# A change to a kernel

A Trainium2 kernel in Tile for eight cores. Each change is traced through the code before it is run; then its result is given, and at the end why.

## The inputs

From the reference program:

~~~python
D_MODEL = 1024
BATCH = 1
SEQ = 2048
DEPTH = 1
CHUNK = 64
Q_BLOCK = 2 * CHUNK
N_META = 16
HEAD_DIM = 64
SB_HEADS = 8
SB_WIDTH = SB_HEADS * HEAD_DIM
LRU_WIDTH = D_MODEL - SB_WIDTH
LRU_BLOCKS = 8
LRU_BLOCK_DIM = LRU_WIDTH // LRU_BLOCKS
LRU_C = 8.0
LRU_CONV = 4
D_FF = 2816
FFN_CONV = 3
IN_COLS = 3 * SB_WIDTH + 2 * LRU_WIDTH
EPS = 1e-6
kernel_name = "hymba_stickbreak_rglru_convffn"
_drawn_inputs = setup_float32
def setup_float32(seed: int = 0) -> dict:
    key = jax.random.key(0)
    ks = jax.random.split(key, 24)
    f32 = jnp.float32
    def nrm(k, shape, scale):
        return jax.random.normal(k, shape, f32) * scale
    a8 = jax.random.uniform(ks[12], (DEPTH, LRU_WIDTH), f32, 0.9, 0.999)
    a_base = a8 ** (1.0 / LRU_C)
    lru_lambda = jnp.log(a_base) - jnp.log1p(-a_base)
    return {
        "x": nrm(ks[0], (BATCH, SEQ, D_MODEL), 1.0),
        "meta_tokens": nrm(ks[1], (N_META, D_MODEL), 1.0),
        "norm1_g": 1.0 + nrm(ks[2], (DEPTH, D_MODEL), 0.01),
        "w_in": nrm(ks[3], (DEPTH, D_MODEL, IN_COLS), D_MODEL ** -0.5),
        "q_norm_g": 1.0 + nrm(ks[4], (DEPTH, HEAD_DIM), 0.01),
        "k_norm_g": 1.0 + nrm(ks[5], (DEPTH, HEAD_DIM), 0.01),
        "conv_w": nrm(ks[6], (DEPTH, LRU_CONV, LRU_WIDTH), LRU_CONV ** -0.5),
        "conv_b": nrm(ks[7], (DEPTH, LRU_WIDTH), 0.01),
        "w_rg_a": nrm(ks[8], (DEPTH, LRU_BLOCKS, LRU_BLOCK_DIM, LRU_BLOCK_DIM), LRU_BLOCK_DIM ** -0.5),
        "b_rg_a": nrm(ks[9], (DEPTH, LRU_WIDTH), 0.01),
        "w_rg_i": nrm(ks[10], (DEPTH, LRU_BLOCKS, LRU_BLOCK_DIM, LRU_BLOCK_DIM), LRU_BLOCK_DIM ** -0.5),
        "b_rg_i": nrm(ks[11], (DEPTH, LRU_WIDTH), 0.01),
        "lru_lambda": lru_lambda,
        "w_out": nrm(ks[13], (DEPTH, D_MODEL, D_MODEL), D_MODEL ** -0.5),
        "norm2_g": 1.0 + nrm(ks[14], (DEPTH, D_MODEL), 0.01),
        "w_ffn_in": nrm(ks[15], (DEPTH, D_MODEL, 2 * D_FF), D_MODEL ** -0.5),
        "ffn_conv_w": nrm(ks[16], (DEPTH, FFN_CONV, 2 * D_FF), FFN_CONV ** -0.5),
        "ffn_conv_b": nrm(ks[17], (DEPTH, 2 * D_FF), 0.01),
        "w_ffn_out": nrm(ks[18], (DEPTH, D_FF, D_MODEL), D_FF ** -0.5),
    }
def setup_float32(seed=0):
    import zlib
    import numpy as np
    out = dict(_drawn_inputs(seed))
    spreads = {}
    factors = {'norm1_g': 8.0,
     'q_norm_g': 51.186,
     'k_norm_g': 45.778,
     'b_rg_a': 47.665,
     'b_rg_i': 37.288,
     'norm2_g': 41.292,
     'ffn_conv_b': 40.565,
     'conv_b': 7.113}
    for name, (base, spread) in spreads.items():
        noise = np.random.default_rng([zlib.crc32(name.encode()), seed]).standard_normal(out[name].shape)
        drawn = base * np.exp(spread * noise) if base else spread * noise
        out[name] = __import__('jax').numpy.asarray(drawn.astype(out[name].dtype))
    for name, factor in factors.items():
        out[name] = (out[name] * factor).astype(out[name].dtype)
    return out
def setup_inputs():
    return {k: jnp.asarray(v).astype(jnp.bfloat16) for k, v in setup_float32(0).items()}
~~~

## The kernel

This version passes the check below.

~~~python
import heapq
import concourse.bass as bass
import concourse.tile as tile
from concourse import mybir
from concourse.libnrt import PhysicalAddress, get_dma_mask_from_physical, logical_to_physical_core_id
F32 = mybir.dt.float32
BF = mybir.dt.bfloat16
AF = mybir.ActivationFunctionType
OP = mybir.AluOpType
RG = [list(range(8))]
EPS = 1e-6
ALL = ("core_a", "core_b", "hbm")
NB = 17
FIRST = 1040
NFF = 22
def input_shard_spec():
    return {
        "conv_w": (None, None, ALL),
        "conv_b": (None, ALL),
        "w_rg_a": (None, ALL, None, None),
        "b_rg_a": (None, ALL),
        "w_rg_i": (None, ALL, None, None),
        "b_rg_i": (None, ALL),
        "lru_lambda": (None, ALL),
    }
class Bank:
    def __init__(self):
        self.t, self.eng = 0.0, None
class Slots:
    def __init__(self, tiles, banks=None):
        self.tiles = tiles
        self.free = list(range(len(tiles)))
        self.banks = banks or [None] * len(tiles)
class Op:
    def __init__(self, eng, dur, fn, deps, prio, lat, acq, n, use):
        self.eng, self.dur, self.fn, self.prio, self.lat, self.acq, self.n = eng, dur, fn, prio, lat, acq, n
        self.deps = [d for d in deps if d is not None]
        self.use = use
        self.succ = []
        self.rel = []
        self.tile = self.slot = None
        self.nrel = 0
        self.t0 = self.t1 = None
class Gate:
    def __init__(self, slots, op):
        self.slots, self.op = slots, op
class Sched:
    X = 0.11
    BIAS = 1.0
    WAIT = 1.2
    def __init__(self):
        self.ops = []
        self.marks = {}
    def add(self, eng, dur, fn, deps=(), prio=0, lat=0.0, acq=None, rel=(), use=()):
        o = Op(eng, dur, fn, deps, prio, lat, acq, len(self.ops), use)
        self.ops.append(o)
        for a in rel:
            if a is not None:
                a.nrel += 1
                o.rel.append(a)
        return o
    def flex(self, durs, fn, *args, **kw):
        o = self.add("*", durs, None, *args, **kw)
        o.fn = lambda: fn(o.eng)
        return o
    def at(self, t):
        return self.add(None, t, None)
    def run(self):
        for o in self.ops:
            o.left = len(o.deps)
            o.ready = 0.0
            for d in o.deps:
                d.succ.append(o)
        ev = []
        engs = {}
        cnt = [0]
        def push(t, kind, o):
            cnt[0] += 1
            heapq.heappush(ev, (t, cnt[0], kind, o))
        def avail(o, t):
            if o.eng is None:
                push(t + o.dur, "done", o)
                return
            for i, e in enumerate(o.dur if isinstance(o.dur, dict) else (o.eng,)):
                engs.setdefault(e, [0.0, [], e])
                heapq.heappush(engs[e][1], (o.prio, o.n, o))
        def backlog(o, e, t):
            if not isinstance(o.dur, dict):
                return True
            first = next(iter(o.dur))
            if e[2] == first:
                return True
            f = engs[first]
            w = max(0.0, f[0] - t)
            for _, _, q in f[1]:
                if q is not o and q.t0 is None and (q.prio, q.n) < (o.prio, o.n):
                    w += q.dur if not isinstance(q.dur, dict) else q.dur[first]
            return w + o.dur[first] > self.BIAS * o.dur[e[2]] + self.WAIT
        def take(o, e, t):
            bs = [b for b in (u.slot[0].banks[u.slot[1]] for u in o.use) if b]
            if any(b.eng != e and b.t > t + 1e-9 for b in bs):
                return False
            if o.acq is not None:
                for p in o.acq if isinstance(o.acq, (list, tuple)) else [o.acq]:
                    if isinstance(p, Gate):
                        if p.op.t1 is None or p.op.t1 > t:
                            continue
                        p = p.slots
                    ok = [i for i in p.free if not p.banks[i] or p.banks[i].eng == e or p.banks[i].t <= t + 1e-9]
                    if ok:
                        p.free.remove(ok[0])
                        o.slot = (p, ok[0])
                        o.tile = p.tiles[ok[0]]
                        if p.banks[ok[0]]:
                            bs.append(p.banks[ok[0]])
                        break
                else:
                    return False
            d = o.dur[e] if isinstance(o.dur, dict) else o.dur
            for b in bs:
                b.t, b.eng = max(b.t, t + d), e
            return True
        for o in self.ops:
            if not o.left:
                push(0.0, "avail", o)
        order = []
        while ev:
            t = ev[0][0]
            while ev and ev[0][0] <= t + 1e-9:
                _, _, kind, o = heapq.heappop(ev)
                if kind == "avail":
                    avail(o, t)
                elif kind == "done":
                    for a in o.rel:
                        a.nrel -= 1
                        if a.nrel == 0:
                            a.slot[0].free.append(a.slot[1])
                    for s in o.succ:
                        s.left -= 1
                        s.ready = max(s.ready, t + (0.05 if s.eng == o.eng else self.X) + o.lat)
                        if s.left == 0:
                            push(max(t, s.ready), "avail", s)
            for e in engs.values():
                if e[0] > t + 1e-9 or not e[1]:
                    continue
                skipped = []
                while e[1]:
                    x = heapq.heappop(e[1])
                    o = x[2]
                    if o.t0 is not None:
                        continue
                    if backlog(o, e, t) and take(o, e[2], t):
                        if isinstance(o.dur, dict):
                            o.eng, o.dur = e[2], o.dur[e[2]]
                        o.t0, o.t1 = t, t + o.dur
                        e[0] = o.t1
                        order.append(o)
                        push(o.t1, "done", o)
                        push(o.t1, "wake", None)
                        break
                    skipped.append(x)
                for x in skipped:
                    heapq.heappush(e[1], x)
        stuck = [o for o in self.ops if o.eng is not None and o.t0 is None]
        assert not stuck, f"{len(stuck)} operations were never started"
        return order
def pe_t(cols):
    return cols / 2050.0 + 0.03
def act_t(n, psum=True, ptr=0):
    return n / 1200.0 + (0.051 if psum else 0.093) + 0.093 * ptr
def dve_t(n, c=1.0):
    return n * c / 960.0 + 0.07
def pool_t(n):
    return n * 2.56 / 1200.0 + 0.13
def kernel(tc, ins, outs):
    nc = tc.nc
    out = outs[0]
    V, S, G, PE, Q = nc.vector, nc.scalar, nc.gpsimd, nc.tensor, nc.sync
    x, meta, w_in = ins["x"], ins["meta_tokens"], ins["w_in"]
    pid = nc.partition_id()
    pools = []
    def pool(name, bufs=1, space=None):
        cm = tc.tile_pool(name=name, bufs=bufs, **({"space": space} if space else {}))
        p = cm.__enter__()
        pools.append(cm)
        return p
    cst = pool("cst")
    ar = pool("ar")
    off = [0]
    def arena(shape, dt, name, bufs=1):
        n = 1
        for v in shape[1:]:
            n *= v
        n = (n * (4 if dt == F32 else 2) + 31) // 32 * 32
        o = off[0]
        off[0] += n * bufs
        if bufs == 1:
            return lambda: ar.tile(shape, dt, name=name, tag=name, bufs=1, offset=o)
        return lambda: [ar.tile(shape, dt, name=f"{name}{i}", tag=f"{name}{i}", bufs=1, offset=o + i * n)
                        for i in range(bufs)]
    a_xT = arena([128, 8, NB * 128], BF, "xT")
    a_wg = arena([128, 8, 320], BF, "wg")
    a_par_r = arena([44, 5, 128], BF, "par_r")
    a_gq_b = arena([128, 2, 64], BF, "gq_b")
    a_g1r = arena([8, 128], BF, "g1r")
    a_st = arena([128, 8], F32, "st", 4)
    a_rr = arena([128, 3], F32, "rr", 4)
    a_jg = arena([128, 128], BF, "jg")
    a_jk = arena([128, 128], BF, "jk")
    a_pk = arena([128, 6, 64], BF, "pk", 4)
    a_kn = arena([128, 64], F32, "kn", 4)
    size0 = off[0]
    off[0] = 0
    a_r, a_a, a_th, a_u = [arena([128, FIRST], F32, n) for n in ("r", "a", "th", "u")]
    a_xcb, a_ii, a_b, a_yb, a_gy, a_h = [arena([128, FIRST], BF, n) for n in ("xcb", "ii", "b", "yb", "gy", "h")]
    off[0] = 0
    a_hT = arena([128, 8, 130], F32, "hT")
    a_hb, a_sq, a_hn = [arena([128, 8, 130], BF, n) for n in ("hb", "sq", "hn")]
    a_r2 = arena([128, 130], F32, "r2")
    a_A = arena([128, NFF, 128], BF, "A")
    a_t0, a_t1 = [arena([128, 128], F32, n, 4) for n in ("t0", "t1")]
    a_sg, a_ug = [arena([128, 128], F32, n, 3) for n in ("sg", "ug")]
    a_fo = arena([128, 1024], BF, "fo")
    a_w2 = arena([128, 2, 512], BF, "w2", 11)
    off[0] = max(off[0], size0)
    evo = off[0]
    a_T = arena([128, 3, NB * 128], BF, "T")
    a_P = arena([128, 513], F32, "P", 4)
    off[0] = evo
    a_EV = arena([128, 8, 1024], BF, "EV")
    mmp = pool("mm", 1, bass.MemoryType.PSUM)
    def banks(n):
        return [Bank() for _ in range(n)]
    mm = Slots([mmp.tile([128, 512], F32, name=f"mm{i}") for i in range(3)], banks(3))
    zs = Slots([mmp.tile([128, 512], F32, name=f"z{i}") for i in range(2)], banks(2))
    WTt = [mmp.tile([128, 512], F32, name=f"WT{i}") for i in range(2)]
    wbanks = banks(2)
    wts = Slots([t[:].bitcast(BF) for t in WTt], wbanks)
    O4 = mmp.tile([128, 4, 64], F32, name="O4")
    os_ = Slots([O4[:, i, :] for i in range(4)], banks(1) * 4)
    wg = a_wg()
    xT = a_xT()
    g1r = a_g1r()
    lam = cst.tile([128, 1], BF, name="lam")
    with nc.allow_non_contiguous_dma(reason="small per-channel parameters"):
        for hf in range(2):
            G.dma_start(out=lam[64 * hf:64 * hf + 64, :], in_=ins["lru_lambda"][0:1, :].rearrange("o c -> c o"))
    G.dma_start(out=g1r[:], in_=ins["norm1_g"][0, :].rearrange("(k p) -> k p", p=128))
    for i in range(5):
        S.dma_start(out=wg[:, :, i * 64:(i + 1) * 64],
                    in_=w_in[0, :, bass.ds(pid * 64 + i * 512, 64)].rearrange("(k p) c -> p k c", p=128))
    V.memset(xT[:, :, 0:112], 0.0)
    Q.dma_start_transpose(out=xT[:, :, 112:128], in_=meta[:, :])
    w1 = cst.tile([128, 8, 5632], BF, name="w1")
    for a, b in ((0, 256), (256, 512), (512, 1024), (1024, 1536), (1536, 2048)):
        Q.dma_start_transpose(out=xT[:, :, 128 + a:128 + b], in_=x[0, a:b, :])
        if a >= 1024:
            k = (a - 1024) // 128
            Q.dma_start(out=w1[:, k:k + 4, 1792:2816], in_=x[0, a:b, :].rearrange("(b p) d -> p b d", p=128))
    gq_b = a_gq_b()
    G.dma_start(out=gq_b[:, 0, :], in_=ins["q_norm_g"][0:1, :].to_broadcast([128, 64]))
    G.dma_start(out=gq_b[:, 1, :], in_=ins["k_norm_g"][0:1, :].to_broadcast([128, 64]))
    ident = cst.tile([128, 128], BF, name="ident")
    G.memset(ident[:], 1.0)
    G.affine_select(out=ident[:], in_=ident[:], compare_op=OP.is_equal, fill=0.0, base=0,
                    pattern=[[-1, 128]], channel_multiplier=1)
    maskneg = cst.tile([128, 128], BF, name="maskneg")
    G.memset(maskneg[:], 0.0)
    G.affine_select(out=maskneg[:], in_=maskneg[:], compare_op=OP.is_gt, fill=-1e30, base=0,
                    pattern=[[-1, 128]], channel_multiplier=1)
    onesb = cst.tile([128, 128], BF, name="onesb")
    V.memset(onesb[:], 1.0)
    mhalf = cst.tile([128, 3], F32, name="mhalf")
    V.memset(mhalf[:], -0.5)
    identm = cst.tile([128, 128], BF, name="identm")
    V.tensor_scalar(out=identm[:], in0=ident[:], scalar1=1.0 / 1024, scalar2=None, op0=OP.mult)
    epsb = cst.tile([128, 1], F32, name="epsb")
    V.memset(epsb[:], EPS)
    par_r = a_par_r()
    V.memset(par_r[:], 0.0)
    lp_b = cst.tile([128, 8], BF, name="lp_b")
    wa_b = cst.tile([128, 2, 128], BF, name="wa_b")
    V.memset(wa_b[:], 0.0)
    with nc.allow_non_contiguous_dma(reason="small per-channel parameters"):
        G.dma_start(out=lp_b[0:64, 0:4], in_=ins["conv_w"][0].rearrange("t c -> c t"))
        for n, nm in enumerate(("conv_b", "b_rg_a", "b_rg_i")):
            G.dma_start(out=lp_b[0:64, 4 + n:5 + n], in_=ins[nm][0:1, :].rearrange("o c -> c o"))
        for n, nm in enumerate(("w_rg_a", "w_rg_i")):
            G.dma_start(out=wa_b[0:64, n, 0:64], in_=ins[nm][0, 0])
    for t in range(3):
        Q.dma_start(out=par_r[:, t, :], in_=ins["ffn_conv_w"][0, t, :].rearrange("(k p) -> k p", p=128))
    Q.dma_start(out=par_r[:, 3, :], in_=ins["ffn_conv_b"][0, :].rearrange("(k p) -> k p", p=128))
    Q.dma_start(out=par_r[0:8, 4, :], in_=ins["norm2_g"][0, :].rearrange("(k p) -> k p", p=128))
    wo = cst.tile([128, 8, 1024], BF, name="wo")
    pre = nc.dram_tensor("pre", [16, 2, 1024], BF)
    XH = cst.tile([128, 1024], BF, name="XH")
    XO = [cst.tile([128, 1024], BF, name=f"XO{h}") for h in range(2)]
    V.memset(XH[:], 0.0)
    Q.dma_start(out=pre[0, :, :], in_=meta[14:16, :])
    Q.dma_start(out=pre[1:16, :, :], in_=x[0].rearrange("(s p) d -> s p d", p=128)[0:15, 126:128, :])
    for hf in range(2):
        Q.dma_start(out=wo[hf * 64:hf * 64 + 64, :, :],
                    in_=ins["w_out"][0, hf * 512:hf * 512 + 512, :].rearrange("(r p) d -> p r d", p=64))
    for h in range(2):
        Q.dma_start(out=XH[2 * h:2 * h + 2, :], in_=pre[bass.ds(pid + 8 * h, 1), :, :].rearrange("o t d -> (o t) d"))
        Q.dma_start(out=XO[h][:], in_=x[0, bass.ds(pid * 128 + 1024 * h, 128), :])
    wf = ins["w_ffn_in"][0].rearrange("(k p) c -> p k c", p=128)
    def load_w1(q):
        c0, c1 = (0, 768, 1408, 2048)[q], (768, 1408, 2048, 2816)[q]
        for s in range(2):
            Q.dma_start(out=w1[:, :, s * 2816 + c0:s * 2816 + c1], in_=wf[:, :, s * 2816 + c0:s * 2816 + c1])
    sp8 = cst.tile([128, 3], F32, name="sp8")
    S.activation(out=sp8[:, 0:1], in_=lam[:], func=AF.Softplus, scale=-1.0)
    S.activation(out=sp8[:, 1:2], in_=sp8[:, 0:1], func=AF.Copy, scale=-8.0)
    S.activation(out=sp8[:, 2:3], in_=sp8[:, 0:1], func=AF.Copy, scale=-16.0)
    S.activation(out=sp8[:, 0:1], in_=sp8[:, 0:1], func=AF.Copy, scale=8.0)
    warm = cst.tile([128, 1], F32, name="warm")
    S.activation(out=warm[:], in_=sp8[:, 0:1], func=AF.Sigmoid)
    load_w1(0)
    load_w1(1)
    g1_ps = wts.tiles[0][:, 0:8]
    PE.transpose(g1_ps, g1r[:], ident[0:8, 0:8])
    g1 = cst.tile([128, 8], F32, name="g1")
    V.tensor_copy(out=g1[:], in_=g1_ps)
    gqk = cst.tile([128, 64], F32, name="gqk")
    V.tensor_tensor(out=gqk[:], in0=gq_b[:, 0, :], in1=gq_b[:, 1, :], op=OP.mult)
    for k in range(8):
        V.tensor_scalar(out=wg[:, k, :], in0=wg[:, k, :], scalar1=g1[:, k:k + 1], scalar2=None, op0=OP.mult)
    T = a_T()
    VV = cst.tile([128, NB, 64], BF, name="VV")
    SB = [cst.tile([128, 8, 130], BF, name=f"SB{h}") for h in range(2)]
    RV = [cst.tile([128, 8, 130], BF, name=f"RV{h}") for h in range(2)]
    BBt = [cst.tile([128, 513], F32, name=f"BB{i}") for i in range(3)]
    for t in BBt:
        V.memset(t[:, 512:513], 1.0)
    BBs = Slots(BBt)
    Ps = Slots(a_P())
    ws_ = Slots([cst.tile([128, 512], BF, name=f"wq{i}") for i in range(3)])
    wss = Slots([cst.tile([128, 4, 128], BF, name=f"wqs{i}") for i in range(3)])
    OBt = [cst.tile([128, 128], BF, name=f"OB{i}") for i in range(2)]
    for t in OBt:
        V.memset(t[:], 0.0)
    OBs = Slots(OBt)
    par = cst.tile([128, 5, 44], F32, name="par")
    lp = cst.tile([128, 8], F32, name="lp")
    dcv = cst.tile([128, 2, 4, 128], BF, name="dcv")
    dsh = cst.tile([128, 2, 128], BF, name="dsh")
    sc = Sched()
    ENG = {"DVE": V, "POOL": G}
    def copy(e, o, i):
        if e == "ACT":
            S.copy(out=o, in_=i)
        else:
            ENG[e].tensor_copy(out=o, in_=i)
    add, at, flex = sc.add, sc.at, sc.flex
    T_W = at(10.5)
    T_P = at(22.0)
    T_par = at(36.0)
    T_x = {b: at((10.5, 10.5, 10.5, 10.5, 10.5, 14.5, 14.5, 14.5, 14.5, 18.0, 18.0, 18.0, 18.0, 25.0, 25.0, 25.0,
                  25.0)[b]) for b in range(NB)}
    T_n = {b: at(21.5 if b < 13 else 28.5) for b in range(9, NB)}
    T_w1 = [at(45.5), at(53.0)]
    T_wo = at(36.0)
    def f_lp():
        V.tensor_copy(out=lp_b[64:128, 0:7], in_=lp_b[0:64, 0:7])
        V.tensor_copy(out=wa_b[64:128, :, 64:128], in_=wa_b[0:64, :, 0:64])
        V.tensor_copy(out=lp[:, 0:7], in_=lp_b[:, 0:7])
        V.memset(dcv[:], 0.0)
        V.memset(dsh[:], 0.0)
        for q in range(2):
            for k in range(4):
                V.tensor_scalar(out=dcv[0:64, q, k, 64 * q:64 * q + 64], in0=ident[0:64, 0:64], scalar1=lp[0:64, k:k + 1],
                                scalar2=None, op0=OP.mult)
            V.tensor_copy(out=dsh[64:128, q, 64 * q:64 * q + 64], in_=ident[64:128, 64:128])
    o_lp = add("DVE", 2.0, f_lp, [T_P], prio=180)
    o_sp = None
    o_pt = add("PE", 0.3, lambda: [PE.transpose(o_pt.tile[:, 44 * t:44 * t + 44], par_r[:, t, :], ident[0:44, 0:44])
                                   for t in range(5)], [T_par], prio=180, acq=wts)
    o_par = add("DVE", 0.3, lambda: V.tensor_copy(out=par[:], in_=o_pt.tile[:, 0:220].rearrange("p (t c) -> p t c", t=5)),
                [o_pt], prio=180, rel=[o_pt], use=[o_pt])
    sts, rrs, pks, kns = [Slots(a()) for a in (a_st, a_rr, a_pk, a_kn)]
    jg, jk = a_jg(), a_jk()
    jx = [RV[h][:].rearrange("p s c -> p (s c)")[:, 0:1024] for h in range(2)]
    def xn(b):
        return w1[:, b - 9, 1792:2816]
    done_T, done_V, sq_ops = {}, {}, []
    def stage_a(b):
        p = 100 + b
        bs = slice(b * 128, b * 128 + 128)
        def f_mm():
            gr = mmo.tile
            for k in range(8 if b <= 8 else 0):
                PE.matmul(gr[:, 0:128], lhsT=xT[:, k, bs], rhs=xT[:, k, bs], start=(k == 0), stop=(k == 7))
            for k in range(8):
                PE.matmul(gr[:, 128:448], lhsT=xT[:, k, bs], rhs=wg[:, k, :], start=(k == 0), stop=(k == 7))
        mmo = add("PE", pe_t(3584 if b <= 8 else 2560), f_mm, [T_W, T_x[b]], prio=p, acq=mm)
        def pp(a, e):
            return mmo.tile[:, 128 + a:128 + e]
        def f_ss(e):
            if b <= 8:
                V.scalar_tensor_tensor(out=jg[:], in0=mmo.tile[:, 0:128], scalar=1.0, in1=identm[:], op0=OP.mult,
                                       op1=OP.mult, accum_out=so.tile[:, 0:1])
            elif e == "ACT":
                S.activation(out=jx[0], in_=xn(b), func=AF.Square, scale=1.0 / 32, accum_out=so.tile[:, 0:1])
            else:
                V.scalar_tensor_tensor(out=jx[1], in0=xn(b), scalar=1.0 / 1024, in1=xn(b), op0=OP.mult,
                                       op1=OP.mult, accum_out=so.tile[:, 0:1])
        if b <= 8:
            so = flex({"DVE": dve_t(128)}, f_ss, [mmo], prio=p, acq=sts, use=[mmo])
        else:
            so = flex({"ACT": 1.05, "DVE": dve_t(1024)}, f_ss, [T_n[b]], prio=p - 1, acq=sts)
            sq_ops.append(so)
        so2 = add("DVE", 0.07, lambda: V.tensor_scalar(out=so.tile[:, 4:5], in0=so.tile[:, 0:1], scalar1=EPS,
                                                       scalar2=None, op0=OP.add), [so], prio=p)
        def f_sq():
            S.activation(out=jk[:, 0:64], in_=pp(0, 64), func=AF.Square, scale=0.125, accum_out=so.tile[:, 1:2])
            S.activation(out=jk[:, 64:128], in_=pp(64, 128), func=AF.Square, scale=0.125,
                         accum_out=so.tile[:, 2:3])
        sq = add("ACT", 0.4, f_sq, [so, mmo], prio=p, use=[mmo])
        s3 = add("DVE", 0.07, lambda: V.scalar_tensor_tensor(
            out=so.tile[:, 5:7], in0=so.tile[:, 4:5].to_broadcast([128, 2]), scalar=EPS, in1=so.tile[:, 1:3],
            op0=OP.mult, op1=OP.add), [so2, sq], prio=p)
        rr = add("POOL", 0.85, lambda: G.tensor_tensor(out=rr.tile[:], in0=so.tile[:, 4:7], in1=mhalf[:], op=OP.pow),
                 [s3], prio=p, acq=rrs, rel=[so])
        kn = add("DVE", dve_t(64) + 0.06, lambda: V.scalar_tensor_tensor(
            out=kn.tile[:], in0=pp(64, 128), scalar=rr.tile[:, 2:3], in1=gqk[:], op0=OP.mult, op1=OP.mult),
            [rr], prio=p, acq=kns, use=[mmo])
        kh = add("DVE", 0.1, lambda: V.tensor_copy(out=kh.tile[:, 0, :], in_=kn.tile[:]), [kn], prio=p, acq=pks)
        kl = add("POOL", 0.28, lambda: G.tensor_tensor(out=kh.tile[:, 1, :], in0=kn.tile[:], in1=kh.tile[:, 0, :],
                                                       op=OP.subtract), [kh], prio=p, rel=[kn])
        qo = add("ACT", 0.5, lambda: [
            S.activation(out=kh.tile[:, 2:4, :], in_=pp(0, 64).unsqueeze(1).to_broadcast([128, 2, 64]),
                         func=AF.Copy, scale=rr.tile[:, 1:2]),
            S.activation(out=kh.tile[:, 4:6, :], in_=pp(192, 320), func=AF.Copy, scale=rr.tile[:, 0:1])],
            [rr, kh], prio=p, use=[mmo])
        vo = add("DVE", dve_t(64) + 0.06, lambda: V.tensor_scalar(
            out=VV[:, b, :], in0=pp(128, 192), scalar1=rr.tile[:, 0:1], scalar2=None, op0=OP.mult), [rr], prio=p, use=[mmo])
        fin = add(None, 0.0, None, [qo, vo], rel=[mmo, rr])
        tp = add("PE", pe_t(384), lambda: [PE.transpose(tp.tile[:, i * 128:i * 128 + 128],
                                                        kh.tile[:, 2 * i:2 * i + 2, :], ident[:]) for i in range(3)],
                 [kl, qo], prio=p, acq=wts, rel=[kh])
        done_T[b] = flex({"ACT": act_t(384), "DVE": dve_t(384)},
                         lambda e: copy(e, T[:, :, bs], tp.tile[:, 0:384].rearrange("p (i c) -> p i c", i=3)), [tp], use=[tp], prio=p, rel=[tp])
        done_V[b] = vo
    sb_done = [[], []]
    last = {}
    def attention(j, p):
        chunks = []
        hi = j
        while hi >= 0:
            lo = max(0, hi - 3)
            chunks.append((lo, hi))
            hi = lo - 1
        prev = {"sc": None, "av": None, "o": None}
        for lo, hi in chunks:
            chunk(j, lo, hi, p, prev)
        o, av = prev["o"], prev["av"]
        ob = flex({"ACT": act_t(64), "DVE": dve_t(64)}, lambda e: copy(e, ob.tile[:, 0:64], o.tile), [av], prio=p, acq=OBs,
                  rel=[o], use=[o])
        ot = add("PE", pe_t(128), lambda: PE.transpose(ot.tile[:, 0:128], ob.tile[:], ident[:]), [ob], prio=p, acq=wts,
                 rel=[ob])
        def f_sb(e):
            if j > 0:
                copy(e, SB[(j - 1) // 8][0:64, (j - 1) % 8, 2:130], ot.tile[0:64, 0:128])
            if j < 16:
                copy(e, SB[j // 8][0:64, j % 8, 0:2], ot.tile[0:64, 126:128])
        sb = flex({"ACT": 0.3, "DVE": 0.3}, f_sb, [ot], prio=p, rel=[ot], use=[ot])
        sc.marks[f"att{j}"] = sb
        if j <= 8:
            sb_done[0].append(sb)
        sb_done[1].append(sb)
    def chunk(j, lo, hi, p, prev):
        nb = hi - lo + 1
        c0, c1 = lo * 128, (hi + 1) * 128
        s0 = 112 if (lo == 0 and j > 0) else c0
        n = c1 - s0
        f0 = 512 - n
        diag = hi == j
        def f_qk():
            z = qk.tile
            PE.matmul(z[:, 0:nb * 128], lhsT=T[:, 1, j * 128:j * 128 + 128], rhs=T[:, 0, c0:c1], start=True,
                      stop=not diag)
            if diag:
                PE.matmul(z[:, (nb - 1) * 128:nb * 128], lhsT=ident[:], rhs=maskneg[:], start=False, stop=True)
        qk = add("PE", pe_t(nb * 128 + (128 if diag else 0)), f_qk, [done_T[b] for b in range(lo, hi + 1)] + [done_T[j], last.get("qk")],
                 prio=p, acq=zs)
        sg = add("ACT", act_t(n), lambda: S.activation(out=sg.tile[:, f0:512], in_=qk.tile[:, s0 - c0:c1 - c0],
                                                       func=AF.Sigmoid, scale=-0.125), [qk, last.get("sg")], prio=p, acq=BBs, rel=[qk], use=[qk])
        psc = prev["sc"]
        def f_sc():
            B, P = sg.tile, so.tile
            V.tensor_tensor_scan(out=P[:, f0:513][:, ::-1], data0=B[:, f0:513][:, ::-1], data1=B[:, f0:513][:, ::-1],
                                 initial=(1.0 if psc is None else psc.tile[:, psc.f0:psc.f0 + 1]),
                                 op0=OP.mult, op1=OP.bypass)
        so = add("DVE", dve_t(n, 2) + 0.04, f_sc, [sg, psc, last.get("so")], prio=p, acq=Ps, rel=[sg, psc])
        so.f0 = f0
        last.update(qk=qk, sg=sg, so=so)
        def f_df(e):
            w = df.tile
            if s0 != c0:
                ENG[e].memset(w[:, 0:112], 0.0)
            ENG[e].tensor_tensor(out=w[:, s0 - c0:c1 - c0], in0=so.tile[:, f0 + 1:513], in1=so.tile[:, f0:512],
                            op=OP.subtract)
        df = flex({"POOL": pool_t(n) + 0.05, "DVE": dve_t(n) + 0.05}, f_df, [so], prio=p, acq=ws_, rel=[so])
        tr = add("PE", pe_t(nb * 128), lambda: [PE.transpose(tr.tile[:, i * 128:i * 128 + 128], df.tile[:, i * 128:(i + 1) * 128], ident[:])
                                                for i in range(nb)], [df], prio=p, acq=wts, rel=[df])
        cp = flex({"ACT": act_t(nb * 128), "DVE": dve_t(nb * 128)},
                  lambda e: copy(e, cp.tile[:, 0:nb, :],
                                 tr.tile[:, 0:nb * 128].rearrange("p (b t) -> p b t", t=128)), [tr], use=[tr], prio=p,
                 acq=wss, rel=[tr])
        first = prev["o"] is None
        def f_av():
            o = prev["o"].tile
            for i in reversed(range(nb)):
                PE.matmul(o, lhsT=cp.tile[:, i, :], rhs=VV[:, lo + i, :], start=(lo + i == j), stop=(lo + i == 0))
        av = add("PE", pe_t(nb * 64), f_av, [cp, last.get("av")] + [done_V[b] for b in range(lo, hi + 1)], prio=p,
                 acq=os_ if first else None, rel=[cp], use=[] if first else [prev["o"]])
        if first:
            prev["o"] = av
        prev["av"], prev["sc"] = av, so
        last["av"] = av
    def lru(p):
        yb, u, r, a, th, b, ii, xcb, gy, h = [f() for f in (a_yb, a_u, a_r, a_a, a_th, a_b, a_ii, a_xcb, a_gy, a_h)]
        dT = [done_T[b_] for b_ in range(NB)]
        gts, ys, us = [], [], []
        for c0, c1 in ((0, 512), (512, 1024), (1024, FIRST)):
            g, y, uu = lru_chunk(c0, c1, p, dT, xcb, r, ii, yb, u)
            gts += g
            ys.append(y)
            us.append(uu)
        def f_exp():
            S.activation(out=th[:], in_=r[:], func=AF.Tanh, scale=sp8[:, 0:1])
            S.activation(out=a[:], in_=r[:], func=AF.Exp, scale=sp8[:, 1:2])
            S.activation(out=r[:], in_=r[:], func=AF.Exp, scale=sp8[:, 2:3])
        ex = add("ACT", 3 * act_t(FIRST, False, 1) + 1.3, f_exp, gts + [o_sp], prio=p - 100)
        b2 = add("DVE", dve_t(FIRST), lambda: V.scalar_tensor_tensor(out=th[:], in0=r[:], scalar=1.0, in1=th[:],
                                                                     op0=OP.add, op1=OP.mult), [ex], prio=p - 100)
        sq = add("ACT", act_t(FIRST, False) + 2.6, lambda: S.activation(out=b[:], in_=th[:], func=AF.Sqrt), [b2],
                 prio=p - 100)
        ix = flex({"POOL": pool_t(FIRST), "DVE": dve_t(FIRST, 0.5)}, lambda e: ENG[e].tensor_tensor(
            out=ii[:], in0=ii[:], in1=xcb[:], op=OP.mult), gts, prio=p)
        ib = add("DVE", dve_t(FIRST, 0.5), lambda: V.tensor_tensor(out=ii[:], in0=ii[:], in1=b[:], op=OP.mult),
                 [ix, sq], prio=p - 100)
        s1 = add("DVE", dve_t(FIRST, 2), lambda: V.tensor_tensor_scan(
            out=h[0:64, :], data0=a[0:64, :], data1=ii[0:64, :], initial=0.0, op0=OP.mult, op1=OP.add),
            [ib], prio=p - 100)
        g2 = add("DVE", dve_t(FIRST), lambda: V.scalar_tensor_tensor(out=u[:], in0=u[:], scalar=1.0 / 0.044715,
                                                                     in1=yb[:], op0=OP.add, op1=OP.mult), ys + us, prio=p)
        g4 = add("ACT", act_t(FIRST, False), lambda: S.activation(out=gy[:], in_=u[:], func=AF.Sigmoid,
                                                                  scale=1.5957691216057308 * 0.044715), [g2], prio=p)
        g5 = flex({"POOL": pool_t(FIRST), "DVE": dve_t(FIRST, 0.5)}, lambda e: ENG[e].tensor_tensor(
            out=gy[:], in0=gy[:], in1=yb[:], op=OP.mult), [g4], prio=p)
        def f_s0():
            V.tensor_tensor(out=SB[0][64:128, :, 2:130], in0=gy[0:64, 16:1040].rearrange("p (s c) -> p s c", c=128),
                            in1=h[0:64, 16:1040].rearrange("p (s c) -> p s c", c=128), op=OP.mult)
            V.tensor_tensor(out=SB[0][64:128, 0, 0:2], in0=gy[0:64, 14:16], in1=h[0:64, 14:16], op=OP.mult)
            V.tensor_copy(out=SB[0][64:128, 1:8, 0:2], in_=SB[0][64:128, 0:7, 128:130])
        sb_done[0].append(add("DVE", dve_t(1024, 0.5) + 0.2, f_s0, [g5, s1], prio=p - 100))
        sc.marks.update(ex=ex, b2=b2, sq=sq, s1=s1, g5=g5, s0=sb_done[0][-1])
        hin = cst.tile([128, 1], BF, name="hin")
        hc = add("DVE", 0.07, lambda: V.tensor_copy(out=hin[64:128, :], in_=h[0:64, FIRST - 1:FIRST]), [s1],
                 prio=p + 100)
        s2 = add("DVE", dve_t(FIRST, 2), lambda: V.tensor_tensor_scan(
            out=h[64:128, :], data0=a[64:128, :], data1=ii[64:128, :], initial=hin[64:128, :], op0=OP.mult,
            op1=OP.add), [hc], prio=p + 100)
        def f_s1():
            V.tensor_tensor(out=SB[1][64:128, :, 2:130], in0=gy[64:128, 0:1024].rearrange("p (s c) -> p s c", c=128),
                            in1=h[64:128, 0:1024].rearrange("p (s c) -> p s c", c=128), op=OP.mult)
            V.tensor_copy(out=SB[1][64:128, 1:8, 0:2], in_=SB[1][64:128, 0:7, 128:130])
            V.tensor_copy(out=SB[1][64:128, 0, 0:2], in_=SB[0][64:128, 7, 128:130])
        s1d = add("DVE", dve_t(1024, 0.5) + 0.2, f_s1, [s2, g5, sb_done[0][-1]], prio=p + 100)
        sb_done[1].append(s1d)
        return s1d
    def lru_chunk(c0, c1, p, dT, xcb, r, ii, yb, u):
        n = c1 - c0
        nh = 2 if c0 < 1024 else 1
        def f_cv():
            for q in range(nh):
                for k in range(4):
                    PE.matmul(cv.tile[:, 0:n], lhsT=dcv[:, q, k, :],
                              rhs=T[:, 2, 109 + 1040 * q + c0 + k:109 + 1040 * q + c1 + k],
                              start=(q == 0 and k == 0), stop=(q == nh - 1 and k == 3))
        cv = add("PE", pe_t(4 * nh * n), f_cv, dT + [o_lp], prio=p, acq=mm)
        c1o = add("ACT", act_t(n, True, 1), lambda: S.activation(
            out=xcb[:, c0:c1], in_=cv.tile[:, 0:n], func=AF.Identity, bias=lp[:, 4:5]), [cv], prio=p, rel=[cv], use=[cv])
        res = []
        for i, dst in ((0, r), (1, ii)):
            res.append(lru_gate(i, dst, c0, n, p, c1o, xcb))
        yo = add("PE", pe_t(nh * n), lambda: [PE.matmul(
            yo.tile[:, 0:n], lhsT=dsh[:, q, :], rhs=T[:, 2, 112 + 1040 * q + c0:112 + 1040 * q + c1], start=(q == 0),
            stop=(q == nh - 1)) for q in range(nh)], dT + [o_lp], prio=p + 10, acq=mm)
        y1 = flex({"ACT": act_t(n), "DVE": dve_t(n)}, lambda e: copy(e, yb[:, c0:c1], yo.tile[:, 0:n]), [yo],
                  prio=p + 10, use=[yo])
        u1 = add("ACT", act_t(n), lambda: S.activation(out=u[:, c0:c1], in_=yo.tile[:, 0:n], func=AF.Square), [yo],
                 prio=p + 10, use=[yo])
        add(None, 0, None, [y1, u1], rel=[yo])
        sc.marks.setdefault("cv", cv)
        return res, y1, u1
    def lru_gate(i, dst, c0, n, p, c1o, xcb):
        gp = add("PE", pe_t(n), lambda: PE.matmul(gp.tile[:, 0:n], lhsT=wa_b[:, i, :], rhs=xcb[:, c0:c0 + n], start=True,
                                                  stop=True), [c1o], prio=p, acq=mm)
        return add("ACT", act_t(n, True, 1), lambda: S.activation(out=dst[:, c0:c0 + n], in_=gp.tile[:, 0:n],
                                                                  func=AF.Sigmoid, bias=lp[:, 5 + i:6 + i]), [gp],
                   prio=p, rel=[gp], use=[gp])
    cms = {}
    def f_enter(key, so):
        cm = tc.collective(replica_groups=RG, shared_outs=[so], sems=1)
        cms[key] = (cm, cm.__enter__())
    def f_send(key, dst, src, **kw):
        cm, cc = cms[key]
        (recv,) = cc.sems
        inc = cc.remote_dma_broadcast_einops(dst, src, remote_sem=recv, **kw)
        cc.wait_inc(recv, inc, acquire=[dst])
        cm.__exit__(None, None, None)
    def f_enter_out(h):
        cm = tc.collective(replica_groups=RG, shared_outs=[EV[:]], sems=2, stream=f"out{h}")
        cms[h] = (cm, cm.__enter__())
    def f_send_out(h, d, fo):
        cm, cc = cms[h]
        recv = cc.sems[d]
        ds_ = slice(d * 512, d * 512 + 512)
        for arm in tc.SwitchCoreId([mybir.EngineType.Pool]):
            rank = arm.logical % 8
            base = arm.logical - rank
            dst = logical_to_physical_core_id(base, arm.node_id_4)
            pa = PhysicalAddress.from_phys(dst, node_id=arm.node_id_4)
            cc.remote_dma(EV[:, rank, ds_], fo[:, ds_], remote_sem=recv, pid=pa.pnc, routing_id=pa.rid,
                          dma_engine_mask=get_dma_mask_from_physical(arm.pa.phys, dst))
            if rank == 0:
                n = sum(bin(get_dma_mask_from_physical(logical_to_physical_core_id(base + r, arm.node_id_4),
                                                       dst)).count("1") for r in range(8))
                cc.wait_inc(recv, n, acquire=[EV[:, :, ds_]])
        if d == 1:
            cm.__exit__(None, None, None)
    def ffn_tiles():
        d = {}
        d["hT"], d["hb"], d["sq"], d["hn"], d["r2"], d["A"], d["fo"] = a_hT(), a_hb(), a_sq(), a_hn(), a_r2(), a_A(), a_fo()
        for k, f in (("t0", a_t0), ("t1", a_t1), ("sg", a_sg), ("ug", a_ug), ("w2", a_w2)):
            d[k] = Slots(f())
        return d
    def ffn(h, p, arr, banks, D, prev):
        hT, hb, sq, hn, r2, A, fo = [D[k] for k in ("hT", "hb", "sq", "hn", "r2", "A", "fo")]
        sqs, hns, hbs = [], [], []
        def m_op(m):
            ms = slice(m * 128, (m + 1) * 128)
            def f():
                ps = o.tile
                for r in range(8):
                    if r == 7:
                        PE.matmul(ps[:, 0:2], lhsT=XH[:, ms], rhs=ident[:, 2 * h:2 * h + 2], start=False, stop=False)
                        PE.matmul(ps[:, 2:130], lhsT=XO[h][:, ms], rhs=ident[:], start=False, stop=False)
                    PE.matmul(ps[:, 0:130], lhsT=wo[:, r, ms], rhs=RV[h][:, r, :], start=(r == 0), stop=(r == 7))
            o = add("PE", pe_t(1200), f, [arr, T_wo], prio=p, acq=banks)
            cp = add("DVE", dve_t(130), lambda: V.tensor_copy(out=hT[:, m, :], in_=o.tile[:, 0:130]), [o] + prev["in"],
                     prio=p, use=[o])
            s = add("ACT", act_t(130), lambda: S.activation(out=sq[:, m, :], in_=o.tile[:, 0:130], func=AF.Square), [cp],
                    prio=p, rel=[o], use=[o])
            b = add("POOL", 0.3, lambda: G.tensor_copy(out=hb[:, m, :], in_=hT[:, m, :]), [cp] + prev["out"], prio=p)
            sqs.append(s)
            hbs.append(b)
            hns.append(cp)
        for m in range(8):
            m_op(m)
        ss = add("PE", pe_t(1040), lambda: [PE.matmul(ss.tile[:, 0:130], lhsT=onesb[:], rhs=sq[:, m, :], start=(m == 0),
                                                      stop=(m == 7)) for m in range(8)], sqs, prio=p, acq=banks)
        q1 = add("ACT", act_t(130) + 2.6, lambda: S.activation(out=r2[:], in_=ss.tile[:, 0:130], func=AF.Sqrt,
                                                               scale=1.0 / 1024, bias=epsb[:]), [ss], prio=p - 500,
                 rel=[ss], use=[ss])
        q2 = add("DVE", 1.2, lambda: V.reciprocal(out=r2[:], in_=r2[:]), [q1], prio=p - 500)
        hn_o = [add("DVE", dve_t(130) + 0.06, lambda m=m: V.scalar_tensor_tensor(
            out=hn[:, m, :], in0=hT[:, m, :], scalar=par[:, 4, m:m + 1], in1=r2[:], op0=OP.mult, op1=OP.mult),
            [q2, o_par] + prev["in"], prio=p) for m in range(8)]
        w2o, A_o, in_ops = {}, [], []
        def w2_op(d, q):
            o = add("SP", 0.75, lambda: Q.dma_start(
                out=o.tile[:], in_=ins["w_ffn_out"][0, q * 256:(q + 1) * 256, d * 512:(d + 1) * 512].rearrange(
                    "(i p) c -> p i c", p=128)), [arr if h == 0 else prev["w2go"]], prio=p + q + 11 * d, lat=2.3,
                acq=D["w2"])
            w2o[d, q] = o
        for d in range(2):
            for q in range(NFF // 2):
                w2_op(d, q)
        def cv_op(i, s):
            ch = s * NFF + i
            w1c = T_w1[0 if i < 6 else 1 if i < 11 else 2 if i < 16 else 3]
            o = add("PE", pe_t(1040), lambda: [PE.matmul(o.tile[:, 0:130], lhsT=w1[:, k, ch * 128:(ch + 1) * 128],
                                                         rhs=hn[:, k, :], start=(k == 0), stop=(k == 7))
                                               for k in range(8)], hn_o + [w1c], prio=p + 20 + i, acq=banks)
            in_ops.append(o)
            t0 = add("ACT", act_t(128, True, 2), lambda: S.activation(
                out=t0.tile[:], in_=o.tile[:, 2:130], func=AF.Identity, scale=par[:, 2, ch:ch + 1],
                bias=par[:, 3, ch:ch + 1]), [o], prio=p + 20 + i, acq=D["t0"], use=[o])
            def f1():
                V.scalar_tensor_tensor(out=t0.tile[:], in0=o.tile[:, 1:129], scalar=par[:, 1, ch:ch + 1], in1=t0.tile[:],
                                       op0=OP.mult, op1=OP.add)
                V.scalar_tensor_tensor(out=t1.tile[:], in0=o.tile[:, 0:128], scalar=par[:, 0, ch:ch + 1], in1=t0.tile[:],
                                       op0=OP.mult, op1=OP.add)
            t1 = add("DVE", 0.44, f1, [t0], prio=p + 20 + i, acq=D["t1"], rel=[o, t0], use=[o])
            return t1
        def pair(i):
            u, g = cv_op(i, 0), cv_op(i, 1)
            s = add("ACT", act_t(128, False), lambda: S.activation(out=s.tile[:], in_=g.tile[:], func=AF.Sigmoid), [g],
                    prio=p + 20 + i, acq=D["sg"])
            m = add("POOL", pool_t(128), lambda: G.tensor_tensor(out=m.tile[:], in0=u.tile[:], in1=g.tile[:],
                                                                 op=OP.mult), [u, g], prio=p + 20 + i, acq=D["ug"])
            add(None, 0, None, [m, s], rel=[u, g])
            A_o.append(flex({"POOL": pool_t(128), "DVE": dve_t(128)}, lambda e: ENG[e].tensor_tensor(
                out=A[:, i, :], in0=m.tile[:], in1=s.tile[:], op=OP.mult), [m, s] + prev["out"],
                           prio=p + 20 + i, rel=[m, s]))
        for i in range(NFF):
            pair(i)
        res = []
        def out_i(i, d, po):
            def f():
                ps = po[0].tile
                PE.matmul(ps[:], lhsT=A[:, i, :], rhs=w2o[d, i // 2].tile[:, i % 2, :], start=(i == 0),
                          stop=(i == NFF - 1))
                if i == 0:
                    for m in range(4):
                        PE.matmul(ps[:, m * 128:(m + 1) * 128], lhsT=hb[:, d * 4 + m, 2:130], rhs=ident[:],
                                  start=False, stop=False)
            o = add("PE", pe_t(512 + (512 if i == 0 else 0)), f, [A_o[i], w2o[d, i // 2], po[-1] if po else None] + hbs
                    + (in_ops[-4:] if i == 0 else []),
                    prio=p + 60 + i + 30 * d, acq=banks if i == 0 else None, rel=[w2o[d, i // 2]],
                    use=po[:1])
            po.append(o)
        pos = [[], []]
        for d in range(2):
            for i in range(NFF):
                out_i(i, d, pos[d])
        outs_ = [o for po in pos for o in po]
        for d in range(2):
            res.append(add("ACT", act_t(512), lambda d=d: S.copy(out=fo[:, d * 512:(d + 1) * 512], in_=pos[d][0].tile[:]),
                           [pos[d][-1]] + prev["sent"], prio=p - 500, rel=[pos[d][0]], use=pos[d][:1]))
        en = add("POOL", 0.3, lambda: f_enter_out(h), [prev["ev"], hn_o[-1]] + prev["arr1"], prio=p - 600)
        sd, dmas = [], []
        for d in range(2):
            sd.append(add("POOL", 0.3, lambda d=d: f_send_out(h, d, fo), [res[d], en] + sd[-1:], prio=p - 600, lat=2.7))
            ev = add(None, 0, None, [sd[d]])
            dmas.append(add("SP", 0.6, lambda d=d: Q.dma_start(
                out=out[0, 1024 * h:1024 * h + 1024, d * 512:d * 512 + 512].rearrange("(s p) c -> p s c", p=128),
                in_=EV[:, :, d * 512:d * 512 + 512]), [ev], prio=p + 99, lat=5.0))
        ev = add(None, 0, None, dmas)
        return {"in": in_ops, "out": outs_, "w2go": outs_[-1], "ev": ev, "sent": sd, "arr1": [], "sd": sd[1], "end": ev}
    for b in range(NB):
        stage_a(b)
    for q in (2, 3):
        T_w1.append(add("SP", 7.0, lambda q=q: load_w1(q), sq_ops + T_w1[1:2], prio=0, lat=2.0))
    for j in range(9):
        attention(j, 200 + 10 * j)
    lru(150)
    en0 = add("POOL", 0.3, lambda: f_enter("x0", RV[0][:]), [done_T[16]], prio=0)
    sd0 = add("POOL", 0.5, lambda: f_send("x0", RV[0][:], SB[0][:], rearrange="R p S c -> S p R c"), sb_done[0] + [en0],
              prio=0, lat=3.5)
    arr0 = add(None, 0, None, [sd0])
    for j in range(9, NB):
        attention(j, 200 + 10 * j)
    en1 = add("POOL", 0.3, lambda: f_enter("x1", RV[1][:]), [arr0], prio=0, lat=3.0)
    sd1 = add("POOL", 0.5, lambda: f_send("x1", RV[1][:], SB[1][:], rearrange="R p S c -> S p R c"), sb_done[1] + [en1],
              prio=0, lat=3.5)
    arr1 = add(None, 0, None, [sd1])
    D = ffn_tiles()
    EV = a_EV()
    o_ev = add("POOL", 3.6, lambda: G.memset(EV[:], 0.0), [last["sg"], last["so"], last["av"]], prio=5000)
    ga = [Gate(zs, last["sg"]), Gate(Slots(WTt, wbanks), last["av"])]
    st = ffn(0, 1000, arr0, [mm, ga[0]], D, {"in": [], "out": [], "sent": [], "arr1": [arr1], "ev": o_ev})
    st1 = ffn(1, 2000, arr1, [mm, zs, ga[1]], D, st)
    sc.marks.update({"A8": done_T[8], "A16": done_T[16], "x0": sd0, "x1": sd1, "o0": st["sd"], "o1": st1["sd"], "end": st1["end"]})
    order = sc.run()
    with tc.manual_schedule():
        for o in order:
            if o.fn is not None:
                o.fn()
    for cm in reversed(pools):
        cm.__exit__(None, None, None)
~~~

## The check

Each version is built for the chip and then run in the instruction-level simulator with its race detector on. The run must end, and the outputs must be finite and agree with the reference within bounds. A version can fail by a data race, a semaphore race, a deadlock, NaN or inf, wrong values, a read of memory that it has not written, or a refusal by the build. The simulator fills memory that was never written with NaN and refuses most reads of bytes that still belong to an earlier tile. Tile gives a tile its slot at its first write; tiles of one tag take their slots in the order in which the code first writes them, while other ready work may be reordered; a deadlock over slots is found when the kernel is built.

## Change 1, to the kernel above

~~~diff
--- before.py
+++ after.py
@@ -218,7 +218,7 @@
     a_hb, a_sq, a_hn = [arena([128, 8, 130], BF, n) for n in ("hb", "sq", "hn")]
     a_r2 = arena([128, 130], F32, "r2")
     a_A = arena([128, NFF, 128], BF, "A")
-    a_t0, a_t1 = [arena([128, 128], F32, n, 4) for n in ("t0", "t1")]
+    a_t0, a_t1 = [arena([128, 128], F32, n, m) for n, m in (("t0", 5), ("t1", 6))]
     a_sg, a_ug = [arena([128, 128], F32, n, 3) for n in ("sg", "ug")]
     a_fo = arena([128, 1024], BF, "fo")
     a_w2 = arena([128, 2, 512], BF, "w2", 11)
@@ -226,6 +226,12 @@
     evo = off[0]
     a_T = arena([128, 3, NB * 128], BF, "T")
     a_P = arena([128, 513], F32, "P", 4)
+    bbo = off[0]
+    a_BB = arena([128, 513], F32, "BB", 3)
+    a_wq = arena([128, 512], BF, "wq", 3)
+    off[0] = bbo
+    a_A1 = arena([128, NFF, 128], BF, "A1")
+    a_hb1 = arena([128, 8, 130], BF, "hb1")
     off[0] = evo
     a_EV = arena([128, 8, 1024], BF, "EV")
     mmp = pool("mm", 1, bass.MemoryType.PSUM)
@@ -330,12 +336,12 @@
     VV = cst.tile([128, NB, 64], BF, name="VV")
     SB = [cst.tile([128, 8, 130], BF, name=f"SB{h}") for h in range(2)]
     RV = [cst.tile([128, 8, 130], BF, name=f"RV{h}") for h in range(2)]
-    BBt = [cst.tile([128, 513], F32, name=f"BB{i}") for i in range(3)]
+    BBt = a_BB()
     for t in BBt:
         V.memset(t[:, 512:513], 1.0)
     BBs = Slots(BBt)
     Ps = Slots(a_P())
-    ws_ = Slots([cst.tile([128, 512], BF, name=f"wq{i}") for i in range(3)])
+    ws_ = Slots(a_wq())
     wss = Slots([cst.tile([128, 4, 128], BF, name=f"wqs{i}") for i in range(3)])
     OBt = [cst.tile([128, 128], BF, name=f"OB{i}") for i in range(2)]
     for t in OBt:
@@ -632,6 +638,8 @@
                 cc.wait_inc(recv, n, acquire=[EV[:, :, ds_]])
         if d == 1:
             cm.__exit__(None, None, None)
+    def late_tiles():
+        return {"A": a_A1(), "hb": a_hb1()}
     def ffn_tiles():
         d = {}
         d["hT"], d["hb"], d["sq"], d["hn"], d["r2"], d["A"], d["fo"] = a_hT(), a_hb(), a_sq(), a_hn(), a_r2(), a_A(), a_fo()
@@ -655,7 +663,7 @@
                      prio=p, use=[o])
             s = add("ACT", act_t(130), lambda: S.activation(out=sq[:, m, :], in_=o.tile[:, 0:130], func=AF.Square), [cp],
                     prio=p, rel=[o], use=[o])
-            b = add("POOL", 0.3, lambda: G.tensor_copy(out=hb[:, m, :], in_=hT[:, m, :]), [cp] + prev["out"], prio=p)
+            b = add("POOL", 0.3, lambda: G.tensor_copy(out=hb[:, m, :], in_=hT[:, m, :]), [cp], prio=p)
             sqs.append(s)
             hbs.append(b)
             hns.append(cp)
@@ -674,7 +682,7 @@
         def w2_op(d, q):
             o = add("SP", 0.75, lambda: Q.dma_start(
                 out=o.tile[:], in_=ins["w_ffn_out"][0, q * 256:(q + 1) * 256, d * 512:(d + 1) * 512].rearrange(
-                    "(i p) c -> p i c", p=128)), [arr if h == 0 else prev["w2go"]], prio=p + q + 11 * d, lat=2.3,
+                    "(i p) c -> p i c", p=128)), [arr if h == 0 else prev["w2go"]], prio=(p if h else min(PO, 1060)) + q + 11 * d, lat=2.3,
                 acq=D["w2"])
             w2o[d, q] = o
         for d in range(2):
@@ -690,12 +698,12 @@
             t0 = add("ACT", act_t(128, True, 2), lambda: S.activation(
                 out=t0.tile[:], in_=o.tile[:, 2:130], func=AF.Identity, scale=par[:, 2, ch:ch + 1],
                 bias=par[:, 3, ch:ch + 1]), [o], prio=p + 20 + i, acq=D["t0"], use=[o])
-            def f1():
-                V.scalar_tensor_tensor(out=t0.tile[:], in0=o.tile[:, 1:129], scalar=par[:, 1, ch:ch + 1], in1=t0.tile[:],
-                                       op0=OP.mult, op1=OP.add)
-                V.scalar_tensor_tensor(out=t1.tile[:], in0=o.tile[:, 0:128], scalar=par[:, 0, ch:ch + 1], in1=t0.tile[:],
-                                       op0=OP.mult, op1=OP.add)
-            t1 = add("DVE", 0.44, f1, [t0], prio=p + 20 + i, acq=D["t1"], rel=[o, t0], use=[o])
+            t1a = add("DVE", dve_t(128) + 0.06, lambda: V.scalar_tensor_tensor(
+                out=t0.tile[:], in0=o.tile[:, 1:129], scalar=par[:, 1, ch:ch + 1], in1=t0.tile[:], op0=OP.mult,
+                op1=OP.add), [t0], prio=p + 20 + i, use=[o])
+            t1 = add("DVE", dve_t(128) + 0.06, lambda: V.scalar_tensor_tensor(
+                out=t1.tile[:], in0=o.tile[:, 0:128], scalar=par[:, 0, ch:ch + 1], in1=t0.tile[:], op0=OP.mult,
+                op1=OP.add), [t1a], prio=p + 20 + i, acq=D["t1"], rel=[o, t0], use=[o])
             return t1
         def pair(i):
             u, g = cv_op(i, 0), cv_op(i, 1)
@@ -705,7 +713,7 @@
                                                                  op=OP.mult), [u, g], prio=p + 20 + i, acq=D["ug"])
             add(None, 0, None, [m, s], rel=[u, g])
             A_o.append(flex({"POOL": pool_t(128), "DVE": dve_t(128)}, lambda e: ENG[e].tensor_tensor(
-                out=A[:, i, :], in0=m.tile[:], in1=s.tile[:], op=OP.mult), [m, s] + prev["out"],
+                out=A[:, i, :], in0=m.tile[:], in1=s.tile[:], op=OP.mult), [m, s],
                            prio=p + 20 + i, rel=[m, s]))
         for i in range(NFF):
             pair(i)
@@ -721,10 +729,11 @@
                                   start=False, stop=False)
             o = add("PE", pe_t(512 + (512 if i == 0 else 0)), f, [A_o[i], w2o[d, i // 2], po[-1] if po else None] + hbs
                     + (in_ops[-4:] if i == 0 else []),
-                    prio=p + 60 + i + 30 * d, acq=banks if i == 0 else None, rel=[w2o[d, i // 2]],
+                    prio=po_ + 0.02 * i + d, acq=banks if i == 0 else None, rel=[w2o[d, i // 2]],
                     use=po[:1])
             po.append(o)
         pos = [[], []]
+        po_ = p + 60 if h else PO
         for d in range(2):
             for i in range(NFF):
                 out_i(i, d, pos[d])
@@ -742,6 +751,7 @@
                 in_=EV[:, :, d * 512:d * 512 + 512]), [ev], prio=p + 99, lat=5.0))
         ev = add(None, 0, None, dmas)
         return {"in": in_ops, "out": outs_, "w2go": outs_[-1], "ev": ev, "sent": sd, "arr1": [], "sd": sd[1], "end": ev}
+    PO = 2020
     for b in range(NB):
         stage_a(b)
     for q in (2, 3):
@@ -761,9 +771,14 @@
     arr1 = add(None, 0, None, [sd1])
     D = ffn_tiles()
     EV = a_EV()
-    o_ev = add("POOL", 3.6, lambda: G.memset(EV[:], 0.0), [last["sg"], last["so"], last["av"]], prio=5000)
+    o_ev = [flex({"POOL": 0.55, "ACT": 0.95, "DVE": 0.34}, lambda e, r=r: (
+        S.activation(out=EV[:, r, :], in_=ident[:].unsqueeze(1).to_broadcast([128, 8, 128]), func=AF.Copy, scale=0.0)
+        if e == "ACT" else ENG[e].memset(EV[:, r, :], 0.0)), [last["sg"], last["so"], last["av"]], prio=900)
+            for r in range(8)]
+    o_ev = add(None, 0, None, o_ev)
     ga = [Gate(zs, last["sg"]), Gate(Slots(WTt, wbanks), last["av"])]
     st = ffn(0, 1000, arr0, [mm, ga[0]], D, {"in": [], "out": [], "sent": [], "arr1": [arr1], "ev": o_ev})
+    D.update(late_tiles())
     st1 = ffn(1, 2000, arr1, [mm, zs, ga[1]], D, st)
     sc.marks.update({"A8": done_T[8], "A16": done_T[16], "x0": sd0, "x1": sd1, "o0": st["sd"], "o1": st1["sd"], "end": st1["end"]})
     order = sc.run()
~~~

### Trace

1. The hunks in the diff's order.
- `a_t0, a_t1`: 5 and 6 buffers of [128,128] F32 instead of 4 and 4. Everything later in that arena section moves.
- `a_BB`, `a_wq` enter the arena after `a_P`; `a_A1`, `a_hb1` start at the same `bbo`.
- `BBt`, `ws_` use the arena instead of `cst`.
- `late_tiles` gives second-half `A` and `hb`.
- `hb` copy and the `A_o` product lose `prev["out"]`.
- `w2_op` priority for h=0 becomes 1060+q+11d.
- `f1` splits into `t1a` and `t1`.
- `out_i` gets priority `po_ + 0.02*i + d`; `PO = 2020`.
- The `EV` clear becomes eight flexible pieces at priority 900, joined by an engineless operation; `D.update(late_tiles())` comes between the two `ffn` calls.

2. Space: does the growth fit? FFN section in bytes per partition: hT 4160, hb/sq/hn 6240, r2 544, A 5632, t0/t1 11*512 = 5632, sg/ug 3072, fo 2048, w2 22528, total 49856. The first section is 46592, so `evo` = 49856. T is 13056 and P is 4*2080 = 8320, so `bbo` = 71232. BB 3*2080 and wq 3*1024 give 9312, end 80544. A1 5632 plus hb1 2080 is 7712, inside that.

3. `cst` at 32-byte rounding: w1 90112, four 128-column BF tiles 1024, wa_b 512, wo 16384, XH and XO 6144, gqk 256, VV 2176, SB and RV 8320, wqs 3072, OB 512, par 896, dcv 2048, dsh 512, nine small tiles 288. Sum 132256. With the arena: 212800. The Trainium skill's SBUF page leaves 224 - 16 = 208 KiB, which is 212992. The sum fits, with little left. The old total was 211264, so growth is exactly three 512-byte buffers. A hidden allocation could break it, but no printed line makes one.

4. Who owns the `bbo` bytes? BB0 to BB2 cover offsets 0 to 6240, wq0 6240 to 7264, wq1 7264 to 8288. A1 covers 0 to 5632 and hb1 5632 to 7712. Is an A1 or hb1 write placed before the last BB or wq use? The first hb1 write follows `cp`, which follows `o` with deps `[arr, T_wo]`, and arr is `arr1`. `arr1` needs `sd1`, which needs `sb_done[1]`, where every j from 0 to 16 is appended. Each `sb` follows `ot`, `ob`, and the row's last `av`. Every `av` follows `cp`, `tr` (reads wq), `df` (writes wq), `so` (reads BB) and `sg` (writes BB). All uses precede, in emitted order and through real data.

5. Is BB written before read at its new place? `V.memset(t[:, 512:513], 1.0)` still runs on each BB tile, `sg` writes f0:512, and the scan reads f0:513. Those bytes lie above `evo`, so no first-section or LRU tile shares them, and the ones survive through attention. wq: `df` clears 0:112 when `s0 != c0` and writes the rest of nb*128, and `tr` reads only nb*128. Names `BB0`, `wq0`, `A1`, `hb1` meet no other tag in `ar`.

6. Which half gets which tile? `ffn(0, ...)` binds `A` and `hb` from `D` at its call; the update comes after it, so h=0 keeps the old tiles and h=1 gets A1, hb1. The removed waits protected only these two buffers. h=0 `out_i` reads `A` and `hb`; h=1 writes neither. hT still waits through `cp` with `prev["in"]`; `fo` still waits on `prev["sent"]`. `sq`, `hn` and `r2` stay shared, behind `prev["in"]`.

7. The moved arena neighbours: t0/t1 now occupy 16576 to 22208, sg/ug to 25280, fo to 27328, w2 to 49856. LRU tiles end at 29120 (gy 24960 to 27040, h 27040 to 29120). Does `w2` slot 0 now hit a live `h`? h=0 loads wait only on `arr0`, which does not include `s1d`. The slot already overlapped gy and h (25792 to 27840) before. `s2` and `s1d` run at 250, ahead of attention rows 6 to 8 that `arr0` needs, and take about 3.6 us against 0.5 plus 3.5 us for the exchange. The LRU part of the computed timetable is not touched by the diff. In the kernel's own `Sched` this is ordered by timetable rather than by an edge, but with no new shortening; Tile itself makes the slot's first write wait for the last use of `h`.

8. `t1a` and `t1`: `t1a` rewrites `t0.tile` in place, `t1` reads it and releases `o` and `t0`. Release counts stay one each. `use=[o]` is on both, so the bank table still separates ACT and DVE. The DVE read after write on `t0` is an ordinary tile dependence. `f1` did the same two instructions.

9. `EV` pieces: rows r = 0, 3, 7 write `EV[:, r, :]`, 1024 columns; eight of them cover all. The ACT form has output [128,1024] and input [128,8,128]: equal counts, unequal ranks. The passing `qo` writes a [128,2,64] output from `pp(192, 320)`, a [128,128] input, so that builder call accepts regrouping. Input `ident` is finite, so times 0.0 is zero. DVE and GpSimd memsets are on SBUF, legal.

10. Does clearing sooner hit T or P? EV spans 49856 to 66240: T and part of P. The clear waits on last `sg`, `so`, `av`. The av chain passes every `df`, the last P reader; the qk chain passes every T row-0 and row-1 read. T row 2 is read by `cv` and `yo` at priorities 150 and 160, ready once all `done_T` are; row 16 of attention at 360 needs `done_T[16]` too and takes many more PE operations. The reads are emitted earlier. `en` still waits for the joined `o_ev`, so the ready signal follows all eight clears. RV already has ACT and DVE writers before its own `f_enter`.

11. Could the new priorities starve PSUM? h=0 has mm and zs, five banks; h=1 adds two WT banks. h=1 `m_op` at 2000 may hold banks until `prev["in"]`, but h=0 `cv_op` at 1020+i is tried first on every freed bank. With all in-operations started, they drain, the h=1 copies run, then h=0 `out_i` at 2020 to 2021.42 precedes h=1 `cv_op` at 2040. Its two banks are released by `res` at priority 500. No closed cycle appears.

12. w2: 22 loads over 11 slots. d=0 loads q 0 to 10 fill them; slot q frees after outs 2q and 2q+1, for d=1. Priorities 1060 to 1081 keep that order. h=1 loads wait on `prev["w2go"]`, the last h=0 out. The PSUM chain keeps `po[-1]`, so start at i=0 and stop at i=21 stay ordered despite the new priority. `PO` and `po_` are bound before use.

13. Weighing: no certain fault was found. The riskiest new access is the A1/hb1 write over BB and wq, closed by `sb_done[1].append(sb)` under `sd1`. What remains is the small margin and the order of step 7, for which the kernel's own `Sched` has no edge. The forecast is a pass.

Verdict before the run: it passes the check (chance of passing: 86 in 100).

### Result

The version passed the check.

## Why change 1 passed

A near version deadlocked:

~~~text
concourse.bass_interp.DeadlockException: Deadlock detected!
Tile P1_225 (needed by I-556, InstTensorScalarPtr from kernel.py::500) is waiting for a slot of tag 'P1' (without tag= or offset=, a tile's tag is its name) of pool 'ar' (bufs=1); live tiles on the bytes of that tag's free slots: BB0_218.
If tiles on the same bytes must be live at the same time, give one of them other bytes, for example with offset= or a larger ring window.
Core 0, ins I-557, InstTensorScalarPtr from kernel.py::409 deadlocked waiting for instruction I-556, InstTensorScalarPtr from kernel.py::500 to start in instruction I-557
[cut]
~~~

From that version to this one:

~~~diff
--- before.py
+++ after.py
@@ -219,5 +219,5 @@
     a_r2 = arena([128, 130], F32, "r2")
     a_A = arena([128, NFF, 128], BF, "A")
-    a_t0, a_t1 = [arena([128, 128], F32, n, 7) for n in ("t0", "t1")]
+    a_t0, a_t1 = [arena([128, 128], F32, n, m) for n, m in (("t0", 5), ("t1", 6))]
     a_sg, a_ug = [arena([128, 128], F32, n, 3) for n in ("sg", "ug")]
     a_fo = arena([128, 1024], BF, "fo")
@@ -227,11 +227,9 @@
     a_T = arena([128, 3, NB * 128], BF, "T")
     a_P = arena([128, 513], F32, "P", 4)
-    off[0] = evo
-    off[0] = evo + 8 * 1024 * 2
+    bbo = off[0]
     a_BB = arena([128, 513], F32, "BB", 3)
     a_wq = arena([128, 512], BF, "wq", 3)
-    off[0] = evo + 8 * 1024 * 2
+    off[0] = bbo
     a_A1 = arena([128, NFF, 128], BF, "A1")
-    off[0] = max(off[0], evo + 8 * 1024 * 2 + 3 * 2080)
     a_hb1 = arena([128, 8, 130], BF, "hb1")
     off[0] = evo
@@ -685,5 +683,5 @@
             o = add("SP", 0.75, lambda: Q.dma_start(
                 out=o.tile[:], in_=ins["w_ffn_out"][0, q * 256:(q + 1) * 256, d * 512:(d + 1) * 512].rearrange(
-                    "(i p) c -> p i c", p=128)), [arr if h == 0 else prev["w2go"]], prio=(p if h else PO) + q + 11 * d, lat=2.3,
+                    "(i p) c -> p i c", p=128)), [arr if h == 0 else prev["w2go"]], prio=(p if h else min(PO, 1060)) + q + 11 * d, lat=2.3,
                 acq=D["w2"])
             w2o[d, q] = o
@@ -732,5 +730,5 @@
             o = add("PE", pe_t(512 + (512 if i == 0 else 0)), f, [A_o[i], w2o[d, i // 2], po[-1] if po else None] + hbs
                     + (in_ops[-4:] if i == 0 else []),
-                    prio=po_ + i + 30 * d, acq=banks if i == 0 else None, rel=[w2o[d, i // 2]],
+                    prio=po_ + 0.02 * i + d, acq=banks if i == 0 else None, rel=[w2o[d, i // 2]],
                     use=po[:1])
             po.append(o)
@@ -754,5 +752,5 @@
         ev = add(None, 0, None, dmas)
         return {"in": in_ops, "out": outs_, "w2go": outs_[-1], "ev": ev, "sent": sd, "arr1": [], "sd": sd[1], "end": ev}
-    PO = 2100
+    PO = 2020
     for b in range(NB):
         stage_a(b)
~~~

The change was most easily broken by the arena offset of the moved `BB` tiles. The `BB` and `P` tiles are live together: `sg` writes `B`, the scan reads `B` and writes `P`, and the column `t[:, 512:513]` set to 1.0 must last through attention.

In the passing version `bbo = off[0]` follows `a_P = arena([128, 513], F32, "P", 4)`. `P` ends at 49856 + 13056 + 8320 = 71232, where `BB0` starts.

The near version set `off[0] = evo + 8 * 1024 * 2`, which clears `EV` but not `P`. Relative to `evo`, `P1` is 15136 to 17216 and `BB0` is 16384 to 18464, so they share 832 bytes. `P0` ends at 15136 and is clear, which fits `P1` being the first tile named. The message states it: `P1_225` waits, and the live tile on its bytes is `BB0_218`. I-557 waits for I-556; its role in the cycle is not printed.

The deciding rule comes from the message: tiles on the same bytes cannot be live at the same time.

`A1` and `hb1` do share bytes with `BB` and `wq`, but only after attention. Their writes follow `arr1`, hence `sd1` and `sb_done[1].append(sb)` for every row.

On a chip. No chip run of this version is shown, and a pass in the simulator leaves that open.

The trace in hindsight. The forecast was right. Step 2 decided it by placing `bbo` at 71232, after `P`; step 4 closed the later reuse by `A1` and `hb1`. The question whether `BB` meets `P` was never asked; step 5 tested only tiles below `evo`, so the near version's fault was avoided by arithmetic rather than named.

Step 7 is false at "take about 3.6 us": the printed durations of `s2` and `s1d` are 2.24 and 0.80, together 3.04.

Step 11 is false at "precedes h=1 `cv_op` at 2040": `p + 20 + i` with p = 2000 gives 2020 + i. The h=1 `cv_op` of i = 0 and i = 1 therefore fall among the h=0 `out_i` at 2020 to 2021.42, and only those from i = 2 on rank behind all of them. The step's order of banks was thus not shown as stated, though the version passed.

Steps 2 and 3 recount correctly: 49856, 132256 and 212800. The result settles that the tiles fit. It settles the ACT operand of unequal rank in step 9 only if the timetable gave ACT a piece of the clear, which is not printed. Step 9 rested partly on the passing `qo`.

To carry over. When tiles move from their own pool space into an arena with hand-set offsets, compare the byte range of each with every tile live at the same time, not only with the tile meant to reuse those bytes later.
